# A change to a kernel

A Trainium2 kernel in raw Bass. Each change is traced through the code before it is run; then its result is given, and at the end why.

## The inputs

From the reference program:

~~~python
D_MODEL = 2048
BATCH = 1
SEQ = 256
DEPTH = 1
N_MIXERS = 2
HEAD_DIM = 128
GDN_QK_HEADS = D_MODEL // HEAD_DIM
GDN_V_HEADS = 2 * GDN_QK_HEADS
GDN_CONV = 4
GDN_CHUNK = 64
GDN_DQK = GDN_QK_HEADS * HEAD_DIM
GDN_DV = GDN_V_HEADS * HEAD_DIM
GDN_CONV_CH = 2 * GDN_DQK + GDN_DV
GDN_IN = GDN_CONV_CH + GDN_DV + 2 * GDN_V_HEADS
NSA_Q_HEADS = D_MODEL // HEAD_DIM
NSA_KV_HEADS = NSA_Q_HEADS // 4
NSA_GROUP = NSA_Q_HEADS // NSA_KV_HEADS
N_BRANCH = 3
CMP_LEN = 32
CMP_STRIDE = 16
SLC_LEN = 64
SLC_TOP = 16
WINDOW = 512
NSA_QBLOCK = 64
NSA_DQ = NSA_Q_HEADS * HEAD_DIM
NSA_DKV = NSA_KV_HEADS * HEAD_DIM
NSA_IN = NSA_DQ + 6 * NSA_DKV + NSA_Q_HEADS * N_BRANCH
_FF_RAW = -(-8 * D_MODEL // 3)
D_FF = -(-_FF_RAW // 256) * 256
ROPE_THETA = 10000.0
POS_OFFSET_MAX = 32768
LN_EPS = 1e-5
NORM_EPS = 1e-6
ALPHA_DN = (2 * DEPTH) ** 0.25
BETA_DN = (8 * DEPTH) ** -0.25
CHUNK = 64
CONV_WIDTH = D_MODEL
CONV_K = 3
SSM_WIDTH = D_MODEL // 2
SSM_GROUP = 16
SSM_STATE = 64
def setup_inputs(seed=0):
    out = dict(first_inputs(seed))
    for name, value in second_inputs(seed + 1).items():
        if name != "x":
            out[name + "_2"] = value
    return out
def setup_inputs(seed=0):
    import zlib
    import numpy as np
    out = dict(_drawn_inputs(seed))
    spreads = {}
    factors = {'mod_b': 4.884,
     'ln_b': 3.617,
     'gdn_norm_w': 3.353,
     'norm_g_2': 5.887,
     'a_re_2': 64.0,
     'a_im_2': 64.0,
     'log_dt_2': 64.0,
     'b_re_2': 64.0,
     'b_im_2': 64.0,
     'c_re_2': 64.0,
     'c_im_2': 64.0,
     'b_glu_2': 200.0,
     'final_g_2': 22.039,
     'd_skip_2': 4.817,
     'w_glu_2': 7.005,
     'w_out_b_2': 4.262}
    for name, (base, spread) in spreads.items():
        noise = np.random.default_rng([zlib.crc32(name.encode()), seed]).standard_normal(out[name].shape)
        drawn = base * np.exp(spread * noise) if base else spread * noise
        out[name] = __import__('jax').numpy.asarray(drawn.astype(out[name].dtype))
    for name, factor in factors.items():
        out[name] = (out[name] * factor).astype(out[name].dtype)
    return out
~~~

## The kernel

This version passes the check below. Parts that the changes do not touch are left out, as marked.

~~~python
import math
from contextlib import ExitStack
import concourse.bass as bass
import concourse.mybir as mybir
F32 = mybir.dt.float32
F32R = mybir.dt.float32r
ALU = mybir.AluOpType
ACT = mybir.ActivationFunctionType
P = 128
T = 256
TT = T // P
D = 2048
KD = D // P
NH = 32
NQK = 16
NIT = NQK // 2
VH = 4
GQ, GK, GV, GZ, GB, GA = 0, 2048, 4096, 8192, 12288, 12320
FF = 5632
KF = FF // P
PAIRS = 32
ALPHA = 2.0 ** 0.25
LN_EPS = 1e-5
EPS = 1e-6
LEVELS = (2, 4, 8, 16, 32)
BIG = -1.0e30
V_MODB, V_C, V_FG = 0, 96, 112
V_LNG, V_LNB, V_NG, V_CW2 = 128, 160, 192, 208
V_CW = 256
V_NW, V_BGLU, V_DSK = 512, 513, 521
V_ROWS = (128, 128, 128, 128, 17)
def order(*names):
    return {n: i + 1 for i, n in enumerate(names)}
PEO = order("ssq", "rows", "gram", "ktok", "t2", "x2", "tx2", "u2", "x4", "tx4", "u4", "x8",
            "tx8", "u8", "x16", "tx16", "u16", "x32", "tx32", "u32", "x64", "ux64", "v0", "md0", "s", "o0", "r",
            "qs", "v1", "o1", "md1")
VO = order("qn", "qkn", "dt", "lt", "lm", "at", "tc", "uc", *[f"{a}{s}" for s in LEVELS for a in ("x", "t")],
           "x64", "u64", "md0", "o0", "rhs1", "o1", "oz", "md1", "on", "og")
AO = order("rnq", "rn", "exp", "kg", "vtok", "z", *[f"u{s}" for s in LEVELS], "v0", "s", "qs", "v1", "qkv", "rstd")
GO = order("rowm")
LN_QSCALE = -0.5 * math.log(128.0)
N_VEC = 12
NCH = 24
N_GDN = NCH * (NIT + 1)
RING = 3
PAUSE = (3, 4, 23)
# ... lines 47 to 53 stand in the diff
CK_HYB = CK_FD + 8
CK_MIX = CK_HYB + 32
CK_GA = CK_MIX + 128
CK_GLU = CK_GA + 8
CK_TAIL = CK_GLU + 8
CK_LAST = CK_TAIL + 3 * 28
CK_O = CK_LAST + 20
CK_END = CK_O + 32
AHEAD = 3
W_GDN = 128 * (NIT + 1)
def out_chunk(t):
    if t < 8:
        return t // 2 % 2, 12 + 2 * (t // 4) + t % 2, t in (5, 7)
    return 2 + (t - 8) // 16, (t - 8) % 16, (t - 8) % 16 == 15
FIRST = [(g, 2 * c + i) for c in range(4) for g in range(3) for i in range(2)]
def chunk_of(g, n):
    return FIRST[n] if isinstance(g, int) and g == 0 else (n // 8, n % 8)
def gdn_bytes(g, n):
    return sum(32 if chunk_of(g, m)[0] == 0 else 16 for m in range(n % 4, n + 1, 4))
C_V, C_BG, C_CG, C_ZA, C_U, C_ZB, C_GA, C_GB = 0, 2048, 4096, 6144, 8192, 9216, 10240, 12288
MAGIC = 12582912.0
LN2_HI = 0.693359375
LN2_LO = math.log(2.0) - LN2_HI
TURN = (6.28125, 0.0019350051879882812, 2 * math.pi - 6.28125 - 0.0019350051879882812)
AO0 = 1
N_CST = 1 + 4 + 1 + 1 + 6
A0 = {"cond": 1, "vec": 3, "x0": 4, "x3": 7, "sp": 9, "eb": 10, "decay": 12, "tok": 15}
V0 = {"cw": 1, "gc": 2, "beta": 3}
MOD_SEQ = [c + 4 * i for c in range(4) for i in range(2)]
def opening_order():
    def mods(a, b):
        return [("mod", t) for t in range(a, b)]
    def chunk(n):
        return [("chunk", n)]
    def cols(s):
        return [("cols", s)]
    return [
        chunk(0) + mods(9, 11) + chunk(1) + mods(11, 12) + chunk(2) + cols(2) + chunk(3) + mods(12, 16)
        + chunk(4) + cols(3) + chunk(5) + mods(16, 18),
        chunk(6) + mods(18, 19) + chunk(7) + mods(19, 20) + chunk(8) + cols(4) + chunk(9) + mods(20, 24)
        + chunk(10) + cols(5) + chunk(11) + mods(24, 26),
        chunk(12) + mods(26, 28) + chunk(13) + cols(6) + chunk(14) + mods(28, 29) + chunk(15) + mods(29, 32) + cols(7)
# ... lines 96 to 98 left out
def loads_order():
    def beside(first, until, *at):
        return [x for t in range(first, until) for x in [("mod", t)] + [("chunk", n) for n, m in at if m == t]]
# ... lines 102 to 109 left out
def build(nc, A, out):
    ctx = ExitStack()
    with ctx:
        def sb(name, shape, dt=F32):
            return ctx.enter_context(nc.sbuf_tensor(name, shape, dt))
        def sem(name):
            return ctx.enter_context(nc.semaphore(name))
        ident = sb("ident", [P, P])
        ones = sb("ones", [P, P])
        mneg = sb("mneg", [P, P])
        m1t = sb("m1t", [P, P])
        masks = sb("masks", [P, 6, P])
        msk = {s: masks[:, i, :] for i, s in enumerate(LEVELS)}
        vc = sb("vc", [P, 640])
        cwv = vc[:, V_CW:V_CW + 256].rearrange("p (a t) -> p a t", a=4)
        identc = masks[:, 5, 0:64]
        pick2 = masks[0:2 * NH, 5, 64:64 + NH]
        modt = sb("modt", [P, 96])
        cst = sb("cst", [P, 4])
        sc1p = sb("sc1p", [P, KD])
        condt = sb("condt", [P, KD])
        x_at = nc.sbuf_base
        xT = sb("xT", [P, KD, T])
        h_at = nc.sbuf_base
        sb("hT", [P, KD, T])
        wr_at = nc.sbuf_base
        wr = sb("wr", [P, 10, 1024])
        ARENA = 31900
        arena_at = nc.sbuf_base
        arena = sb("arena", [P, ARENA])
        at = [0]
        def take(*shape):
            n = 1
            for s in shape:
                n *= s
            v = arena[:, at[0]:at[0] + n]
            at[0] += n
            assert at[0] <= ARENA, at
            names = "abcd"[:len(shape)]
            return v.rearrange(f"p ({' '.join(names)}) -> p {' '.join(names)}",
                               **{k: s for k, s in zip(names[:-1], shape[:-1])}) if len(shape) > 1 else v
        oT = take(NH, T)
        xtok = oT[:, 0:16, :].rearrange("p a b -> p (a b)").rearrange("p (t n) -> p t n", t=TT)
        vstage = oT[:, 16:19, :].rearrange("p a b -> p (a b)")[:, 0:640].rearrange("p (t n) -> p t n", t=5)
        mw = [take(4, 512) for _ in range(2)]
        acc = take(2, 512)
# ... lines 156 to 161 stand in the diff
        zt = take(8, P)
        Xb = take(8, P)
        tb_at = at[0]
        Tb = take(8, P)
        Xc = Xb.rearrange("p a b -> p (a b)")[:, 0:512].rearrange("p (n t) -> p n t", t=64)
        Ub = take(8, P)
        Tc, Uc = (Tb.rearrange("p a b -> p (a b)")[:, 512 * i:512 * (i + 1)].rearrange("p (n t) -> p n t", t=64)
                  for i in range(2))
        sqb = Xb.rearrange("p a b -> p (a b)")
        db_at = at[0]
        dTb = take(8, P)
        lTb = take(8, P)
        mod_at.append(at[0])
        aTb = take(8, P)
        vtok = take(8, P)
        kg_at = at[0]
        kg0 = take(VH, P)
        vn0 = take(VH, P)
        vn1, rhs1, ob, oz = kg0, vn0, dTb, lTb
        Sb = take(VH, P)
        rowm = take(VH, P)
        take(8)
        take(VH * P - 8)
        tk = take(7, NH)
        tkc = take(7, VH)
        cwc = take(4, 8)
        ssq = take(8)
        rstd = take(8)
        sel = rstd[:, 0:1]
# ... lines 191 to 197 stand in the diff
        cstage = gx[0:KD, 0, 0:P]
        alog = take(4)
        def over(name, byte, *shape):
            return nc.alloc_sbuf_tensor_at(name, [P, *shape], F32R, offset=byte)
        NWB = KD * 64
        wb = [nc.alloc_sbuf_tensor_at(f"wb{p}", [P, NWB], F32R, offset=arena_at + 4 * n)
              for p, n in (("h", tb_at), ("l", db_at))]
        def split(name, off, n):
            return [over(f"{name}{p}", arena_at + 4 * (off + i * n * T), n, T) for i, p in enumerate("hl")]
        ring = lambda i: wr[:, i, :].rearrange("p (k n) -> p k n", n=512)
        wraw = [ring(i) for i in range(4)]
        A1 = NH * T
        B1 = A1 + TT * D
        B2 = B1 + 8192
        o_s = [over("oh", x_at, NH, T), over("ol", arena_at, NH, T)]
        h_s = [over("hh", h_at, KD, T), over("hl", x_at, KD, T)]
        res = arena[:, A1:B1].rearrange("p (t n) -> p t n", t=TT)
        at[0] = 0
        hg_s = split("hg", 0, 4)
        take(8 * T)
        sg = take(4, T)
        hgt = take(4, T)
        lnb_at = at[0]
        xs = arena[:, 0:TT * D].rearrange("p (t n) -> p t n", t=TT)
        assert TT * D == lnb_at
        g_row, b_row = take(D), take(D)
        assert at[0] == A1
        at[0] = B2
        sqo = arena[:, B1:B1 + 512]
        sqj = arena[:, lnb_at:lnb_at + 1024]
        braw = [take(PAIRS, 32) for _ in range(2)]
        craw = [take(8, P) for _ in range(2)]
        bbar = [take(PAIRS, 32) for _ in range(2)]
        btmp = braw[1]
        araw = take(3, P)
        ldraw = sb("ldraw", [P, 2])
        prm = take(20, PAIRS)
        ga1_row = take(D)
        small_at = at[0]
        cols = take(3, KD)
        bst = take(TT, 4, 6)
        mv = take(TT, 2)
# ... lines 240 to 243 left out
        at[0] = -(-at[0] // 8) * 8
        wx_at = at[0]
# ... lines 246 to 249 left out
        flat = lambda pair, n: arena[:, n:n + D]
# ... lines 251 to 253 left out
        at[0] = 0
# ... lines 255 to 257 left out
        ya_at = at[0]
        yaT = take(KD, T)
        hq = [yaT[:, 4 * (3 - c):4 * (4 - c), :] for c in range(4)]
        assert at[0] <= A1
        at[0] = B1
# ... lines 263 to 266 left out
        cg_at = at[0]
# ... lines 268 to 273 left out
        m_at = at[0]
# ... lines 275 to 279 left out
        gb_at = at[0]
        ucur = [take(T) for _ in range(2)]
        assert at[0] <= small_at and gb_at + 4 * T <= small_at
# ... lines 283 to 290 left out
        at[0] = 0
        glu = take(8, T)
        gat = take(4, T)
        assert at[0] <= ya_at
        at[0] = gb_at
# ... lines 296 to 318 left out
        s_res = sem("s_res")
# ... lines 320 to 326 left out
        s_mc = sem("s_mc")
        s_sel = sem("s_sel")
        s_mw = [sem(f"s_mw{i}") for i in range(2)]
        s_hi = sem("s_hi")
        s_low = sem("s_low")
        s_pk = sem("s_pk")
        s_mt = sem("s_mt")
        s_h1, s_h2, s_h3 = sem("s_h1"), sem("s_h2"), sem("s_h3")
        s_wb1, s_wb2 = sem("s_wb1"), sem("s_wb2")
        s_cd = sem("s_cd")
        s_qk = sem("s_qk")
        s_sq1 = sem("s_sq1")
        s_ot = sem("s_ot")
        s_zh = sem("s_zh")
        s_zo = sem("s_zo")
        s_cv = sem("s_cv")
        s_acc = sem("s_acc")
        s_pe = sem("s_pe")
        s_v = sem("s_v")
        s_a = sem("s_a")
        s_g = sem("s_g")
        s_cst = sem("s_cst")
        s_p0 = sem("s_p0")
        s_a0 = sem("s_a0")
        s_v0 = sem("s_v0")
        s_vv, s_aa, s_gg = sem("s_vv"), sem("s_aa"), sem("s_gg")
        s_ev = sem("s_ev")
        s_hg = sem("s_hg")
        s_mv = sem("s_mv")
        s_rs = sem("s_rs")
        s_xn = sem("s_xn")
        s_tr = sem("s_tr")
        s_hx = sem("s_hx")
        s_hn = sem("s_hn")
        s_x2 = sem("s_x2")
        s_sq = sem("s_sq")
        s_bc = sem("s_bc")
        s_bd = sem("s_bd")
        s_be = sem("s_be")
        s_fin = sem("s_fin")
        s_half = sem("s_half")
        s_mid = sem("s_mid")
        s_pw = sem("s_pw")
        s_fg = sem("s_fg")
        s_late = sem("s_late")
        s_fa = sem("s_fa")
        s_sg = sem("s_sg")
        s_hc = sem("s_hc")
        s_lc = sem("s_lc")
        s_ck = sem("s_ck")
        s_oh = sem("s_oh")
        s_os = sem("s_os")
        s_hm = sem("s_hm")
        s_ht = sem("s_ht")
        s_dn = sem("s_dn")
        s_raw = sem("s_raw")
        s_craw = [sem(f"s_craw{i}") for i in range(2)]
        s_braw = sem("s_braw")
        s_pp = sem("s_pp")
        s_ap = sem("s_ap")
        s_vx = sem("s_vx")
        s_vp = sem("s_vp")
        s_ut = sem("s_ut")
        s_zr = sem("s_zr")
        s_uz = sem("s_uz")
        s_rr = sem("s_rr")
        s_rb = sem("s_rb")
        s_hu = sem("s_hu")
        s_hv = sem("s_hv")
        s_cg = sem("s_cg")
        s_vo = sem("s_vo")
        s_vf = sem("s_vf")
        s_tp = sem("s_tp")
        s_co = sem("s_co")
        s_bf = sem("s_bf")
        s_bg = sem("s_bg")
        s_za = sem("s_za")
        s_ya = sem("s_ya")
        s_cur = sem("s_cur")
        s_tab = sem("s_tab")
        s_xp = sem("s_xp")
        s_h = sem("s_h")
        s_yp = sem("s_yp")
        s_yt = sem("s_yt")
        s_gate = sem("s_gate")
        s_gel = sem("s_gel")
        s_glu = sem("s_glu")
        s_yg = sem("s_yg")
        s_yl = sem("s_yl")
        s_yah = sem("s_yah")
# ... lines 417 to 434 left out
        w_in = A["gdn_w_in"][0].rearrange("(k p) n -> p k n", p=P)
        mod_w = A["mod_w"][0].rearrange("(k p) n -> p k n", p=P)
        w_out = A["gdn_w_out"][0].rearrange("(k p) n -> p k n", p=P)
        w_in2 = A["w_in_2"][0].rearrange("(k p) n -> p k n", p=P)
        w_oa = A["w_out_a_2"][0].rearrange("(k p) n -> p k n", p=P)
        w_ob = A["w_out_b_2"][0].rearrange("(k p) n -> p k n", p=P)
        w_glu = A["w_glu_2"][0].rearrange("(k p) n -> p k n", p=P)
        w_o = A["w_o_2"][0].rearrange("(k p) n -> p k n", p=P)
        w_gu = A["ffn_w_gu"][0].rearrange("(k p) n -> p k n", p=P)
        w_down = A["ffn_w_down"][0].rearrange("(k p) n -> p k n", p=P)
        block = ctx.enter_context(nc.Block())
        @block.sync
        def _(sp):
            def mod_load(t):
# ... lines 449 to 451 left out
                sp.dma_start(wm[t % 6], mod_w[:, k:k + 4, ch * 512:(ch + 1) * 512]).then_inc(s_mod[t % 6], 16)
# ... lines 453 to 461 left out
            for t in range(9):
                mod_load(t)
                if t == 3:
                    sp.dma_start(xtok, A["x"][0].rearrange("(t p) n -> p t n", p=P)).then_inc(s_x, 16)
# ... lines 466 to 482 left out
            def load(j, per, c, src):
                if isinstance(j, int) and c < 4:
                    sp.wait_ge(s_low, N_GDN + c + 1)
                sp.wait_ge(s_lc, j * per + (c + 1))
                sp.dma_start(wraw[c % 4], src).then_inc(s_w[c % 4], 16)
            def loads(j, per, c, w, first, n, cols=0):
                for t in range(n):
                    src = w[:, 2 * t:2 * t + 2, first:]
                    load(j, per, c + t, src[:, :, bass.ds(cols, 512)])
# ... lines 492 to 494 left out
                        load(j, per, c + 2 * n + t, w_down[:, bass.ds(k * 4 + 2 * t, 2), n * 512:(n + 1) * 512])
            for half in range(2):
                for g in range(2):
                    loads(0, 0, 4 * half + 2 * g, w_out[:, 24 + 4 * half:28 + 4 * half, :], 512 * g, 2)
            for g in range(2):
                loads(0, 0, 8 + 16 * g, w_out, 512 * (g + 2), 16)
            loads(0, 0, CK_FF, w_gu, 0, 8)
            loads(0, 0, CK_FF + 8, w_gu, FF, 8)
            with sp.Fori(0, KF // 4 - 1) as j:
                loads(j, 24, CK_FB, w_gu, 512, 8, j * 512)
                loads(j, 24, CK_FB + 8, w_gu, FF + 512, 8, j * 512)
                down_loads(j, 24, CK_FB + 16, j)
            down_loads(0, 0, CK_FD, KF // 4 - 1)
            with sp.Fori(0, 2) as j:
                loads(j, 16, CK_HYB, w_in2, C_U, 8, j * 512)
                loads(j, 16, CK_HYB + 8, w_in2, C_ZB, 8, j * 512)
            with sp.Fori(0, 4) as j:
                for g, col in enumerate((C_V, C_CG, C_ZA, C_BG)):
                    loads(j, 32, CK_MIX + 8 * g, w_in2, col, 8, j * 512)
            loads(0, 0, CK_GA, w_in2, C_GA, 8)
            for i in range(2):
                loads(0, 0, CK_GLU + 4 * i, w_glu, 512 * i, 4)
            for n in range(4):
                c = CK_TAIL + 28 * n
                loads(0, 0, c, w_in2, C_GB + 512 * n, 8)
                loads(0, 0, c + 8, w_oa, 512 * n, 8)
                loads(0, 0, c + 16, w_ob, 512 * n, 4)
                if n < 3:
                    loads(0, 0, c + 20, w_in2, C_GA + 512 * (n + 1), 8)
            for g in range(4):
                loads(0, 0, CK_O + 8 * g, w_o, 512 * g, 8)
            for i, (t, half) in enumerate(((0, 0), (0, 1), (1, 1))):
                sp.wait_ge(s_fin, i + 1)
                cols = slice(1024 * half, 1024 * half + 1024)
                sp.dma_start(out[0, t * P:(t + 1) * P, cols], res[:, t, cols]).then_inc(s_out, 16)
            sp.wait_ge(s_out, 32 * TT)
        @block.gpsimd
        def _(pool):
            link, restart = chain(pool, s_gg)
            def mod_load(base, t):
                pool.wait_ge(s_acc, base + (t - 1))
                k = t % 4
# ... lines 537 to 544 stand in the diff
                nc.gpsimd.tensor_tensor(wl[c % RING][:], wraw[c % 4], wh[c % RING][:].bitcast(F32), ALU.subtract)\
                    .then_inc(s_low, 1)
            link(nc.gpsimd.memset(ident[:], 0.0))
            nc.gpsimd.affine_select(out=ident[:], in_=ident[:], compare_op=ALU.not_equal, fill=1.0, base=0,
                                    pattern=[[-1, P]], channel_multiplier=1).then_inc(s_cst, 1)
            with nc.allow_non_contiguous_dma("gate weights"):
                pool.dma_start(wba.rearrange("p (k n) -> p k n", k=KD), w_in[:, :, GB:GB + 64]).then_inc(s_wba, 16)
                pool.dma_start(alog[0:NH, 0:1], A["gdn_a_log"].rearrange("a h -> h a")).then_inc(s_wba, 16)
                pool.dma_start(alog[0:NH, 1:2], A["gdn_dt_bias"].rearrange("a h -> h a")).then_inc(s_wba, 16)
            nc.gpsimd.memset(ones[:], 1.0).then_inc(s_cst, 1)
            for c, v in enumerate((EPS, LN_EPS, LN_QSCALE, 1.0)):
                nc.gpsimd.memset(cst[:, c:c + 1], v).then_inc(s_cst, 1)
            link(nc.gpsimd.memset(mneg[:], 0.0))
            nc.gpsimd.affine_select(out=mneg[:], in_=mneg[:], compare_op=ALU.is_ge, fill=BIG, base=0,
                                    pattern=[[1, P]], channel_multiplier=-1).then_inc(s_cst, 1)
            for s, m in [(1, m1t)] + list(msk.items()):
                link(nc.gpsimd.memset(m[:], 0.0))
                nb = P // (2 * s)
                half = m[:].rearrange("p (b two s) -> p b two s", two=2, s=s)
                v = half[:, :, 1, :] if s == 1 else half[:, :, 0, :]
                lo, hi = (0, 0) if s == 1 else (s, 2 * s - 1)
                link(nc.gpsimd.memset(v, 1.0))
                link(nc.gpsimd.affine_select(out=v, in_=v, compare_op=ALU.is_ge, fill=0.0, base=-lo,
                                             pattern=[[-2 * s, nb], [0, s]], channel_multiplier=1))
                nc.gpsimd.affine_select(out=v, in_=v, compare_op=ALU.is_ge, fill=0.0, base=hi,
                                        pattern=[[2 * s, nb], [0, s]], channel_multiplier=-1).then_inc(s_cst, 1)
            def batch(it, last=False):
                restart()
                rows = gcT[0:2 * NH, 0:P].unsqueeze(1).broadcast_to([2 * NH, VH, P])
                pick = pick2[:, bass.ds(it * VH, VH)].unsqueeze(2).broadcast_to([2 * NH, VH, P])
                nc.gpsimd.tensor_tensor(rowm[0:2 * NH], rows, pick, ALU.mult).then_inc(s_g, 1)
                for t in range(1, 22):
                    if t == 5:
                        pool.wait_ge(s_v, it * len(VO) + VO["lm"])
                    low(it + 1, t + 2)
                    if last:
                        if t in (6, 10):
                            mod_load(LATE, 2 + (t - 6) // 4)
                        if t == 18:
                            late_load(4)
                    elif t >= 6 and t % 2 == 0 and t <= 16:
                        mod_load(it * 8 + 32, t // 2 - 1)
                if not last:
                    for t in range(RING):
                        low(it + 2, t)
                        if t < 2:
                            mod_load(it * 8 + 40, t)
            gcT = gx[:, 3, :]
            pool.wait_ge(s_low, 4 + 21)
            pool.wait_ge(s_v0, V0["gc"])
            for t in range(21, NCH):
                low(0, t)
            for t in range(RING):
                low(1, t)
            pool.wait_ge(s_md, 32)
            for t in range(2):
                mod_load(32, t)
            with pool.Fori(0, NIT - 1) as j:
                batch(j)
# ... lines 604 to 611 stand in the diff
                pool.dma_start(araw[0:PAIRS, 0, :], A["a_re_2"][0].rearrange("(r g) p -> r (g p)", g=2)).then_inc(s_raw, 16)
                pool.dma_start(araw[0:PAIRS, 1, :], A["a_im_2"][0].rearrange("(r g) p -> r (g p)", g=2)).then_inc(s_raw, 16)
# ... lines 614 to 627 stand in the diff
                        pool.dma_start(braw[c][64 * g:64 * g + 64, :, 16 * g:16 * g + 16],
                                       A[f"b_{nm}_2"][0].rearrange("(r g) p c -> g p r c", g=2)[g]).then_inc(s_braw, 16)
            def tables(j, q):
                p = bass.ds(j * 8 + q, 1)
                c, s = (tabs[q % 2][:, i, :].rearrange("p (a b) -> p a b", a=16) for i in range(2))
                ta, tb_ = (ptmp[:, i, :].rearrange("p (a b) -> p a b", a=16) for i in range(2))
                big = lambda e: e[:, p, :].squeeze(1).unsqueeze(2).broadcast_to([P, 16, 16])
                small = lambda e: e[:, p, :].squeeze(1).unsqueeze(1).broadcast_to([P, 16, 16])
                tt = nc.gpsimd.tensor_tensor
                pool.wait_ge(s_tab, j * 8 + (q + 1))
                pool.wait_ge(s_h, j * 8 + (q + 1))
                tt(c, big(E16r), small(E1r), ALU.mult)
                link(tt(ta, big(E16i), small(E1i), ALU.mult))
                tt(s, big(E16r), small(E1i), ALU.mult)
                link(tt(tb_, big(E16i), small(E1r), ALU.mult))
                tt(c, c, ta, ALU.subtract)
                tt(s, s, tb_, ALU.add).then_inc(s_tab, 1)
            def row_load(dst, src, sem):
                pool.dma_start(dst, src.unsqueeze(0).broadcast_to([P, D])).then_inc(sem, 16)
            pool.wait_ge(s_ck, CK_FF + 4)
            row_load(g_row, A["ln_g"][0, 0], s_bc)
            row_load(b_row, A["ln_b"][0, 0], s_bc)
            row_load(g2_row, A["ln_g"][0, 1], s_bd)
            pool.wait_ge(s_ev, 5)
            row_load(b2_row, A["ln_b"][0, 1], s_bd)
            def powers():
                cs, sn, ta, tb_ = (prm[:, n, :] for n in (14, 8, 10, 11))
                tt = nc.gpsimd.tensor_tensor
                for er, ei in (early_powers[0:2], early_powers[2:4]):
                    link(nc.gpsimd.memset(er[:, :, 0:1], 1.0))
                    link(nc.gpsimd.memset(ei[:, :, 0:1], 0.0))
                    n = 1
                    while n < 16:
                        w = lambda x: x.unsqueeze(2).broadcast_to([P, PAIRS, n])
                        t0, t1 = (btmp[:, :, 8 * i:8 * i + n] for i in range(2))
                        link(tt(t0, er[:, :, 0:n], w(cs), ALU.mult))
                        link(tt(t1, ei[:, :, 0:n], w(sn), ALU.mult))
                        link(tt(er[:, :, n:2 * n], t0, t1, ALU.subtract))
                        link(tt(t0, er[:, :, 0:n], w(sn), ALU.mult))
                        link(tt(t1, ei[:, :, 0:n], w(cs), ALU.mult))
                        link(tt(ei[:, :, n:2 * n], t0, t1, ALU.add))
                        link(tt(ta, sn, sn, ALU.mult))
# ... lines 670 to 678 left out
            nc.gpsimd.tensor_copy(arena[:, 0:2048], early).then_inc(s_pw, 1)
# ... lines 680 to 699 left out
            row_load(fg_row, A["final_g_2"], s_be)
        @block.tensor
        def _(pe):
            def tr(dst, src):
                n = src.shape[0]
                return nc.tensor.transpose(dst, src, ident[0:n, 0:n])
# ... lines 706 to 752 left out
            def gchunk(g, c):
                first_g = isinstance(g, int) and g == 0
# ... lines 755 to 818 left out
            for c in range(4):
# ... lines 820 to 823 left out
                for kind, n in OPENING[c]:
                    if kind == "chunk":
                        gchunk(0, n)
                    elif kind == "mod":
# ... lines 828 to 834 left out
            def delta(it):
# ... lines 836 to 875 left out
                def block(bank, half, i):
                    col = 512 * (i // 4) + 64 * (i % 4)
                    return bank[64 * half:64 * half + 64, col:col + 64]
# ... lines 879 to 883 left out
                def flip_blocks(bank, src, at):
                    for n in range(8):
                        for b in range(2):
                            r = slice(64 * b, 64 * b + 64)
                            m = nc.tensor.matmul(block(bank, b, slot(n)), src[r, at(n), :], ident[r, r],
# ... lines 889 to 908 left out
                V("at")
# ... lines 910 to 912 left out
                for s in LEVELS:
# ... lines 914 to 920 left out
                    for b, n in each_block():
                        half, i = crossed(s, b, n)
                        r = slice(64 * half, 64 * half + 64)
# ... lines 924 to 955 left out
                def mod_flip(i):
                    pe.wait_ge(s_acc, it * 8 + 36 + 4 * i)
# ... lines 958 to 1059 left out
            for t in range(CK_FF):
# ... lines 1061 to 1063 left out
                elif t == 8:
                    pe.wait_ge(s_ev, 1)
                elif t == 24:
# ... lines 1067 to 1092 left out
                if t == 22:
                    pe.wait_ge(s_acc, LATE + 8)
# ... lines 1095 to 1106 left out
            def flip(n, p, src, bank):
                pe.wait_ge(s_xn, 5 * n + p + 1)
                for k in range(*PIECES[p]):
                    for h in range(TT):
                        m = tr(bank[:, k % 4 * T + h * P:k % 4 * T + (h + 1) * P], src[:, h, k * P:(k + 1) * P])
# ... lines 1112 to 1116 left out
            flip(0, 0, res, pd[0])
            flip(0, 1, res, pd[0])
            pe.wait_ge(s_ap, 9)
            flip(0, 2, res, pd[1])
            def normed(n, t, src, bank):
                if t == 2:
                    flip(n, 3, src, bank)
                if t == 4:
                    pe.wait_ge(s_hx, 5 * n + 2)
                    flip(n, 4, src, pd[0])
# ... lines 1127 to 1146 left out
            tgroup(0, 0, CK_FF, pg[0], h_s, 8, lambda t: normed(0, t, res, pg[1]))
# ... lines 1148 to 1199 left out
            def flip_tokens(src):
                for k in range(4):
                    for h in range(TT):
                        m = tr(pg[1][:, k * T + h * P:k * T + (h + 1) * P], halves(fl(src))[:, h, k * P:(k + 1) * P])
# ... lines 1204 to 1279 left out
        def _(act):
            link, restart = chain(act, s_aa)
            a = nc.scalar.activation
            act.dma_start(cstage, A["c"][0].rearrange("(r c) -> r c", c=P)).then_inc(s_c, 16)
            with nc.allow_non_contiguous_dma("small vectors"):
                rows = []
                def vrow(col, src):
                    n = src.shape[0]
                    tile, r = col // P, col % P
                    assert r + n <= P
                    rows.append((vstage[r:r + n, tile, :], src))
                one = lambda a: a.rearrange("(r c) -> r c", c=P)
                vrow(V_MODB, one(A["mod_b"][0]))
                vrow(V_C, one(A["c"][0]))
                vrow(V_FG, one(A["final_g_2"]))
                vrow(V_LNG, A["ln_g"][0].rearrange("a (r c) -> (a r) c", c=P))
                vrow(V_LNB, A["ln_b"][0].rearrange("a (r c) -> (a r) c", c=P))
                vrow(V_NG, one(A["norm_g_2"][0]))
                vrow(V_CW2, A["conv_w_2"][0].rearrange("a (r c) -> (a r) c", c=P))
                cw = A["gdn_conv_w"][0].rearrange("a (r c) -> (a r) c", c=P)
                vrow(V_CW, cw[0:P, :])
                vrow(V_CW + P, cw[P:2 * P, :])
                vrow(V_NW, A["gdn_norm_w"])
                vrow(V_BGLU, one(A["b_glu_2"][0]))
                vrow(V_DSK, A["d_skip_2"][0].rearrange("(r a) c -> r (a c)", r=8))
                assert len(rows) == N_VEC
                for dst, src in rows:
                    act.dma_start(dst, src).then_inc(s_vec, 16)
# ... lines 1308 to 1356 left out
            def gate_tokens():
                act.wait_ge(s_p0, 8)
                at = lambda t: pd[0][:, 512 + t * NH:512 + (t + 1) * NH]
                a(tk[:, 0:5, :].rearrange("p a b -> p (a b)"), pd[0][:, 512:512 + 5 * NH], ACT.Copy).then_inc(s_a0, 1)
                a(tk[:, 5, :], at(4), ACT.Copy, scale=-1.0).then_inc(s_a0, 1)
                a(tk[:, 6, :], at(5), ACT.Copy).then_inc(s_a0, 1)
            def tap(g, grp):
                if isinstance(g, int) and g == 0:
# ... lines 1365 to 1367 left out
                for n in range(4):
                    a(pend[:, grp * 4 + n, :], pg[grp][:, n * T:(n + 1) * T], ACT.Copy,
                      scale=cwc[:, 3, grp * 4 + n:grp * 4 + n + 1]).then_inc(s_cv, 1)
            def z_out(g, half):
                first_g = isinstance(g, int) and g == 0
                if half == 0 and not first_g:
# ... lines 1374 to 1376 left out
                cut = slice(512 * half, 512 * half + 512)
                a(zpend.rearrange("p a b -> p (a b)")[:, cut], (pd[1] if first_g else pg[0])[:, cut], ACT.Copy)\
                    .then_inc(s_zo, 1)
            def silu_qk(g):
                act.wait_ge(s_cd, g * 2 + 1)
                a(qk.rearrange("p a b -> p (a b)"), pend[:, 0:4, :].rearrange("p a b -> p (a b)"), ACT.Silu).then_inc(s_qk, 1)
            def silu_v(g):
                act.wait_ge(s_cd, g * 2 + 2)
                a(vT.rearrange("p a b -> p (a b)"), pend[:, 4:8, :].rearrange("p a b -> p (a b)"), ACT.Silu).then_inc(s_a, 1)
# ... lines 1386 to 1492 left out
            def beside(j, taps=True):
                steps = delta(j, taps)
                for t in range(1, 24):
# ... lines 1496 to 1499 left out
                    elif taps:
# ... lines 1501 to 1508 left out
                    if isinstance(j, int) and j == NIT - 2 and t in OUT_EARLY:
# ... lines 1510 to 1522 left out
            def stream(j, per, c, n, events={}):
                for t in range(n):
                    if not (isinstance(j, int) and c + t + AHEAD >= CK_END):
# ... lines 1526 to 1588 left out
            def gates(j, per, c, it):
                used(j, per, c)
                if not isinstance(it, int):
# ... lines 1592 to 1608 left out
            def squares_2(n):
                t, i = n // 2, n % 2
                act.wait_ge(s_x2, n + 1)
                link(a(sqr, res[:, t, 1024 * i:1024 * (i + 1)], ACT.Square, accum_out=ssq2[:, t, i:i + 1]))
# ... lines 1613 to 1652 left out
            def out_ga(j, per, c):
                used(j, per, c)
                if not isinstance(j, int):
# ... lines 1656 to 1681 left out
            def squares_o(g):
                act.wait_ge(s_x3, g + 1)
                for t in range(TT):
                    link(a(sqo, res[:, t, 512 * g:512 * (g + 1)], ACT.Square, accum_out=ssq2[:, t, g:g + 1]))
                act.sem_inc(s_sq, 1)
                for t in range(TT):
                    link(a(ssq1[:, t:t + 1], ssq2[:, t, g:g + 1], ACT.Identity, scale=1.0 / D,
                           bias=ssq1[:, t:t + 1] if g else cst[:, 0:1]))
            def inverse_o(t):
                act.wait_ge(s_x3, 4 + t)
                link(a(sqo, res[:, t, 1536:2048], ACT.Square, accum_out=ssq2[:, t, 3:4]))
                link(a(rs[:, t:t + 1], ssq2[:, t, 3:4], ACT.Ln, scale=1.0 / D, bias=ssq1[:, t:t + 1]))
                a(rs[:, t:t + 1], rs[:, t:t + 1], ACT.Exp, scale=-0.5).then_inc(s_rs, 1)
            restart()
            stream(0, 0, CK_O, 32, {8 * g + 12: (lambda g=g: squares_o(g)) for g in range(3)})
            for t in range(TT):
                inverse_o(t)
            act.wait_ge(s_rs, 8)
            act.wait_ge(s_fg, 3)
            a(res[:, 1, 0:1024], res[:, 1, 0:1024], ACT.Copy, scale=rs[:, 1:2]).then_inc(s_fa, 1)
            act.wait_ge(s_fa, 1)
            act.dma_start(out[0, P:T, 0:1024], res[:, 1, 0:1024]).then_inc(s_out, 16)
        @block.vector
        def _(dve):
            v = nc.vector
            link, restart = chain(dve, s_vv)
            stt = v.scalar_tensor_tensor
            def mod_column(s):
                dve.wait_ge(s_cs, s + 1)
                i = 4 * MOD_SEQ[s]
                v.tensor_tensor(modt[:, i:i + 4], pd[0][:, 0:4], vc[:, V_MODB + i:V_MODB + i + 4], ALU.add)\
                    .then_inc(s_mc, 1)
            def hidden_first(c):
                dve.wait_ge(s_mc, 2 * c + 2)
                v.tensor_scalar(sc1p[:, 4 * c:4 * c + 4], modt[:, KD + 4 * c:KD + 4 * c + 4], 1.0, None, ALU.add)\
                    .then_inc(s_mt, 1)
                dve.wait_ge(s_mt, c + 1)
                if c == 0:
                    dve.wait_ge(s_a0, A0["x3"])
                for k in range(4 * c, 4 * c + 4):
                    m = v.tensor_scalar(xT[:, k, :], xT[:, k, :], sc1p[:, k:k + 1], modt[:, k:k + 1], ALU.mult, ALU.add)
                m.then_inc(s_h1, 1)
            def hidden_low(c):
                dve.wait_ge(s_h2, c + 1)
                x4, h4, l4 = (b[:, 4 * c:4 * c + 4, :].rearrange("p a b -> p (a b)") for b in (xT, h_s[0], h_s[1]))
                v.tensor_tensor(l4, x4, h4.bitcast(F32), ALU.subtract).then_inc(s_h3, 1)
            def first_low(n):
                dve.wait_ge(s_hi, n + 1)
                v.tensor_tensor(wl[n % RING][:], wraw[n % 4], wh[n % RING][:].bitcast(F32), ALU.subtract)\
                    .then_inc(s_low, 1)
            def mod_half(base, t, half):
                if half == 0:
                    dve.wait_ge(s_mw[t % 2], base * 8 + (16 * (t // 2 + 1) - 8 * 32))
                for k in range(2 * half, 2 * half + 2):
# ... lines 1736 to 1742 stand in the diff
                        m = stt(out=dst, in0=src, scalar=condt[:, kk:kk + 1], in1=dst,
                                op0=ALU.mult, op1=ALU.add)
                    if k < 3:
                        link(m)
                if half == 1:
                    m.then_inc(s_acc, 1)
                    dve.wait_ge(s_acc, base + t + 1)
            def gate_weights():
                dve.wait_ge(s_wb1, 1)
                for w in range(2):
                    m = v.tensor_tensor(gate_cols(wb[1][:], w), gate_cols(wba, 1 - w), gate_cols(wb[0][:].bitcast(F32), w),
                                        ALU.subtract)
                m.then_inc(s_wb2, 1)
            dve.sem_inc(s_low, 4)
            dve.sem_inc(s_acc, 32)
            dve.wait_ge(s_cst, 1)
            v.tensor_reduce(sel, ident[:].rearrange("p (a b) -> p a b", b=32)[:, :, 0], mybir.AxisListType.X, ALU.add)\
                .then_inc(s_sel, 1)
            restart()
            dve.wait_ge(s_a0, A0["vec"])
            link(v.tensor_copy(cwc[:, :, 0:2], cwv[:, :, 0:2]))
            link(v.tensor_copy(cwc[:, :, 2:4], cwv[:, :, 16:18]))
            v.tensor_copy(cwc[:, :, 4:8], cwv[:, :, 32:36]).then_inc(s_v0, 1)
            mod_column(0)
            gate_weights()
            dve.wait_ge(s_cst, N_CST)
            v.tensor_copy(m1t[64:P, 0:64], m1t[64:P, 64:P])
            v.tensor_copy(identc[0:64], ident[0:64, 0:64])
            v.tensor_copy(identc[64:P], ident[64:P, 64:P])
            for n in range(2):
                v.tensor_copy(pick2[NH * n:NH * (n + 1)], ident[NH * n:NH * (n + 1), NH * n:NH * (n + 1)])
            link(v.tensor_copy(masks[64:P, 0:5, 0:64], masks[64:P, 0:5, 64:P]))
            mod_column(1)
            for c in range(4):
                hidden_first(c)
                first_low(6 * c)
                hidden_low(c)
                first_low(6 * c + 1)
                first_low(6 * c + 2)
                if c < 3:
                    first_low(6 * c + 3)
# ... lines 1784 to 1788 left out
            def conv(g, grp):
                for sh in range(1, 4):
                    if sh == 1:
                        dve.wait_ge(s_cv, g * 8 + 4 * grp + 4)
                    for n in range(4):
                        tile = grp * 4 + n
                        m = stt(out=pend[:, tile, sh:T], in0=pg[grp][:, n * T:(n + 1) * T - sh],
                                scalar=cwc[:, 3 - sh, tile:tile + 1], in1=pend[:, tile, sh:T],
# ... lines 1797 to 1826 left out
            def delta(it, mods):
# ... lines 1828 to 1917 left out
                if isinstance(it, int) and it == NIT - 2:
# ... lines 1919 to 1937 left out
            def mods(base, t):
                for half in (0, 1) if t == 0 else (t,) if 2 <= t < 16 else ():
                    mod_half(base, half // 2, half % 2)
            def iteration(j):
                steps = delta(j, True)
                for t in range(18):
# ... lines 1944 to 1953 left out
                    if isinstance(j, int) and t == 16:
# ... lines 1955 to 1964 left out
            def stream(j, per, c, n, events={}):
                for t in range(n):
                    if not (isinstance(j, int) and c + t + AHEAD >= CK_END):
# ... lines 1968 to 1974 left out
            for t in range(18):
# ... lines 1976 to 1978 left out
                if t % 2 == 0 and t < 16:
                    mod_half(LATE, t // 4, t // 2 % 2)
# ... lines 1981 to 2000 left out
            def stats(g):
                for t in range(TT):
                    link(v.bn_stats(bst[:, t, g, :], res[:, t, 512 * g:512 * (g + 1)]))
            def stats_last(t):
                link(v.bn_stats(bst[:, t, 3, :], res[:, t, 1536:2048]))
                v.bn_aggr(mv[:, t, :], bst[:, t].rearrange("p a b -> p (a b)")).then_inc(s_mv, 1)
            def normalise(dst, p):
                k0, k1 = PIECES[p]
                cut = slice(P * k0, P * k1)
                for t in range(TT):
                    m = v.tensor_scalar(dst[:, t, cut], res[:, t, cut], mv[:, t, 0:1], rs[:, t:t + 1], ALU.subtract,
                                        ALU.mult)
                m.then_inc(s_xn, 1)
            def parts(dst, k, src):
                link(v.tensor_copy(fl(dst[0][:, k, :]), fl(src)))
                return v.tensor_tensor(fl(dst[1][:, k, :]), fl(src), fl(dst[0][:, k, :]).bitcast(F32), ALU.subtract)
# ... lines 2017 to 2083 left out
            def beside(t):
                if t == 3:
                    factors()
                if t in LATE_AT:
                    mod_half(LATE, LATE_AT[t] // 2, LATE_AT[t] % 2)
# ... lines 2089 to 2095 left out
                elif 16 <= t < 24:
                    advance(angle_steps, 7)
                elif t == 24:
                    advance(angle_steps, 1000)
                elif 25 <= t < 37:
                    advance(input_steps, 4)
                elif t == 37:
                    advance(input_steps, 1000)
                g, _, last = out_chunk(t)
                if last:
                    used(0, 0, t)
                    if g == 0:
                        dve.wait_ge(s_ap, 1)
                        dve.wait_ge(s_res, 16)
                    scaled(g, pg[g % 2], ga1_row)
                    part = res[:, :, 512 * g:512 * (g + 1)]
# ... lines 2112 to 2116 left out
            for t in range(TT):
# ... lines 2118 to 2121 left out
                bank, part = halves(pg[1])[:, t, :], res[:, t, 1536:2048]
# ... lines 2123 to 2127 left out
            for p in range(3):
                normalise(res, p)
# ... lines 2130 to 2132 left out
            normalise(res, 3)
            low(0, 0, CK_FF - 1 + AHEAD)
            split_up(0, 2, first_tmp, 4, 6)
            def first_rest():
                split_up(0, 2, first_tmp, 6, 8)
                normalise(res, 4)
            def carry(c):
# ... lines 2140 to 2142 left out
                part = res[:, :, 512 * c:512 * (c + 1)]
# ... lines 2144 to 2156 left out
            def down(j, per, c, n):
                used(j, per, c)
                scaled(n, pd[n % 2], ga2_row)
                part = res[:, :, 512 * n:512 * (n + 1)]
# ... lines 2161 to 2181 left out
            for t in range(TT):
# ... lines 2183 to 2186 left out
                bank, part = halves(pd[1])[:, t, :], res[:, t, 1536:2048]
# ... lines 2188 to 2203 left out
            def x2_step(n):
                t, i = n // 4, n // 2 % 2
                part, cut = res[:, t, 1024 * i:1024 * (i + 1)], slice(1024 * i, 1024 * (i + 1))
# ... lines 2207 to 2356 left out
            def out_o(g):
                used(0, 0, CK_O + 8 * g + 7)
                part = res[:, :, 512 * g:512 * (g + 1)]
                v.tensor_tensor(part, part, halves(pd[g % 2]), ALU.add).then_inc(s_x3, 1)
            def weigh(g):
                dve.wait_ge(s_sq, g + 1)
                dve.wait_ge(s_be, 16)
                part = res[:, :, 512 * g:512 * (g + 1)]
# ... lines 2365 to 2367 left out
            for t in range(TT):
# ... lines 2369 to 2372 left out
                v.tensor_tensor(res[:, t, 1536:2048], res[:, t, 1536:2048], halves(pd[1])[:, t, :], ALU.add).then_inc(s_x3, 1)
            def scaled_out(t, cols):
                return v.tensor_scalar(res[:, t, cols], res[:, t, cols], rs[:, t:t + 1], None, ALU.mult)
            dve.wait_ge(s_fg, 3)
            for t in range(TT):
# ... lines 2378 to 2381 left out
                stt(out=res[:, t, 1536:2048], in0=res[:, t, 1536:2048], scalar=rs[:, t:t + 1], in1=fg_row[:, 1536:2048],
                    op0=ALU.mult, op1=ALU.mult).then_inc(s_fin, 1)
_INS = ["x", "c", "mod_w", "mod_b", "ln_g", "ln_b", "ffn_w_gu", "ffn_w_down", "gdn_w_in", "gdn_conv_w", "gdn_a_log",
# ... lines 2385 to 2401 left out
~~~

## The check

Each version is built for the chip and then run in the instruction-level simulator with its race detector on. The run must end, and the outputs must be finite and agree with the reference within bounds. A version can fail by a data race, a semaphore race, a deadlock, NaN or inf, wrong values, a read of memory that it has not written, or a refusal by the build. The simulator fills memory that was never written with NaN and refuses most reads of bytes that still belong to an earlier tile.

## Change 1, to the kernel above

~~~diff
--- before.py
+++ after.py
@@ -47,7 +47,8 @@
 PIECES = ((0, 2), (2, 4), (4, 8), (8, 12), (12, 16))
 FIRST_PAUSE = (1, 4, 23)
 LATE = NIT * 8 + 24
-LATE_AT = {2: 8, 3: 9, 5: 10, 6: 11, 9: 12, 10: 13, 13: 14, 14: 15}
+LATE_AT = {1: 8, 3: 9, 12: 10, 14: 11, 16: 12, 17: 13, 18: 14, 20: 15}
+LATE_IN = (0, 1, 2, 1)
 CK_FF = 40
 CK_FB = CK_FF + 16
 CK_FD = CK_FB + 24 * (KF // 4 - 1)
@@ -156,6 +157,7 @@
         mod_at = [at[0] + 2048 * i for i in range(3)]
         pend = take(8, T)
         zpend = take(VH, T)
+        qkv = arena[:, at[0]:at[0] + 8 * T].rearrange("p (a b) -> p a b", b=T)
         qk = take(4, T)
         vT = take(VH, T)
         zxb = arena[:, at[0]:at[0] + 16 * P].rearrange("p (a b) -> p a b", b=P)
@@ -191,7 +193,7 @@
         bT = take(T)
         aT = take(T)
         wba = arena[:, kg_at:kg_at + 1024]
-        late = [x.rearrange("p a b -> p (a b)").rearrange("p (k n) -> p k n", n=512) for x in (pend, zxb)]
+        late = [x.rearrange("p a b -> p (a b)").rearrange("p (k n) -> p k n", n=512) for x in (pend, zxb, qkv)]
         late_acc = aTb.rearrange("p a b -> p (a b)")[:, 0:512]
         wm = [arena[:, o:o + 2048].rearrange("p (k n) -> p k n", n=512) for o in mod_at] + mw
         gx = take(4, T)
@@ -537,8 +539,8 @@
                 pool.dma_start(mw[t % 2], mod_w[:, 4 * k:4 * k + 4, bass.ds(base * 128 + (t // 4) * 512, 512)])\
                     .then_inc(s_mw[t % 2], 16)
             def late_load(t):
-                pool.wait_ge(s_acc, LATE + (t - 1))
-                pool.dma_start(late[t % 2], mod_w[:, 4 * (t - 4):4 * (t - 4) + 4, LATE * 128 + 512:LATE * 128 + 1024])\
+                pool.wait_ge(s_acc, LATE + (4 if t < 7 else 6))
+                pool.dma_start(late[LATE_IN[t - 4]], mod_w[:, 4 * (t - 4):4 * (t - 4) + 4, LATE * 128 + 512:LATE * 128 + 1024])\
                     .then_inc(s_mw[t % 2], 16)
             def low(g, c):
                 pool.wait_ge(s_hi, g * NCH + (c + 1))
@@ -604,8 +606,9 @@
             batch(NIT - 1, True)
             restart()
             pool.wait_ge(s_v, NIT * len(VO))
+            pool.dma_start(res, A["x"][0].rearrange("(t p) n -> p t n", p=P)).then_inc(s_res, 16)
             late_load(5)
-            pool.dma_start(res, A["x"][0].rearrange("(t p) n -> p t n", p=P)).then_inc(s_res, 16)
+            late_load(6)
             for m in braw + craw:
                 link(nc.gpsimd.memset(m, 0.0))
             with nc.allow_non_contiguous_dma("small parameters"):
@@ -614,14 +617,13 @@
                 pool.dma_start(ldraw[0:PAIRS, :], A["log_dt_2"][0].rearrange("(r g) -> r g", g=2)).then_inc(s_raw, 16)
                 for c, nm in ((1, "im"), (0, "re")):
                     for g in range(2):
-                        if g == 1:
-                            late_load(7 - c)
                         for i in range(4):
                             pool.wait_ge(s_ck, 4 + 8 * (1 - c) + 4 * g + i)
                             q = 32 * i + 16 * g
                             pool.dma_start(craw[c][q:q + 16, :, 64 * g:64 * g + 64],
                                            A[f"c_{nm}_2"][0].rearrange("(t i g) c p -> i g c t p", i=4, g=2)[i, g])\
                                 .then_inc(s_craw[c], 16)
+                late_load(7)
                 for c, nm in enumerate(("re", "im")):
                     for g in range(2):
                         pool.wait_ge(s_ck, 20 + 2 * c + g)
@@ -1736,7 +1738,7 @@
                     kk = (t % 4) * 4 + k
                     behind = isinstance(base, int) and base == LATE and t >= 4
                     dst = late_acc if behind else acc[:, (t // 4) % 2, :]
-                    src = (late if behind else mw)[t % 2][:, k, :]
+                    src = (late[LATE_IN[t - 4]] if behind else mw[t % 2])[:, k, :]
                     if kk == 0:
                         m = v.tensor_scalar(dst, src, condt[:, kk:kk + 1], None, ALU.mult)
                     else:
~~~

### Trace

**Step 1. Hunks in order.**
- `LATE_AT` moves the late half-tiles to slots 1, 3, 12, 14, 16, 17, 18, 20. `LATE_IN = (0, 1, 2, 1)` is new.
- `qkv` is a view of 8*T columns over `qk` and `vT`.
- `late` gains `qkv` as its third buffer.
- `late_load`: the threshold on `s_acc` becomes LATE+4 for t < 7 and LATE+6 for t = 7. The destination is `late[LATE_IN[t - 4]]`. The semaphore stays `s_mw[t % 2]`.
- After the last batch, the `res` DMA goes before `late_load(5)`, and `late_load(6)` follows at once.
- The `late_load(7 - c)` calls inside the `craw` loops go; `late_load(7)` now follows those loops.
- `mod_half` reads through `LATE_IN`.

**Step 2. Shapes and addresses.** `oT` is 0..8192, `mw` 8192..12288, `acc` 12288..13312. If nothing unseen sits between, `pend` is 13312..15360, `zpend` 15360..16384, `qkv` 16384..18432, and `zxb` (16*P = 2048, covering `zt` and `Xb`) 18432..20480. Each late view is 2048 columns, reshaped to 4 by 512, which matches the DMA source of 4 k-rows by 512. Three distinct buffers, no growth of the arena. In `mod_half` the conditional evaluates `LATE_IN[t - 4]` only when `behind` holds, so t is 4..7 and the index 0..3. Tiles 4, 5, 6, 7 read `pend`, `zxb`, `qkv`, `zxb`, the same as the loads write.

**Step 3. Does the `res` DMA now overwrite `mw` too soon?** `res` is arena A1..B1 = 8192..12288, exactly the two `mw` buffers. The old order put it behind `late_load(5)`, which waited for `s_acc` LATE+4. Now it comes first. However, `late_load(4)` in the last batch at t == 18 now waits for LATE+4 itself on the same queue. `s_acc` starts at 32, and `m.then_inc(s_acc, 1)` fires once per tile, so LATE+4 = 92 means tiles 0 to 3 have been read out of `mw`. The vector loop does those at `mod_half(LATE, t // 4, t // 2 % 2)`, ending at slot 14. That later threshold covers the move.

**Step 4. Could the stronger wait in `late_load(4)` lock up?** Tiles 2 and 3 need pool loads at t = 6 and 10, both earlier than t = 18. Slot 14 of the vector loop needs none of pool's steps beyond 18 in the printed lines. Nothing printed forms a cycle.

**Step 5. Reuse of `zxb` by load 7.** Load 7 overwrites what tile 5 reads. `s_acc` is LATE+5 after tile 4 and LATE+6 after tile 5, and `late_load(7)` waits for LATE+6. Tile 5's second half is at slot 14 (`14: 11`), so the overwrite is ordered.

**Step 6. Progress around load 7.** Pool reaches it after the wait for `s_ck` at 4 + 8 + 4 + 3 = 19. The vector engine first wants load 7 at slot 18, and tile 7 ends at slot 20. The stream has a lead of `AHEAD = 3`, so chunk 18 should not depend on that slot's late tile. PE waits for `s_acc` LATE+8 at t == 22, after slot 20. The exact place of the `s_ck` increment and of the vector engine's stream wait is left out, but the visible order is forward.

**Step 7. Is `qkv` free when load 6 writes it?** `qk` and `vT` feed the delta steps. Load 6 comes after `pool.wait_ge(s_v, NIT * len(VO))`, the end of the last delta on the vector engine, whose results depend on the transposes and products of those tiles. Other tenants of 16384..18432 in this phase would be in left-out lines; no printed view shows one before tile 6 is read. The `braw` and `craw` memsets begin at B2 = 20480, just after `zxb`.

**Step 8. The semaphores of the loads.** `mod_half` waits with `dve.wait_ge(s_mw[t % 2], base * 8 + (16 * (t // 2 + 1) - 8 * 32))`. With LATE = 88 the base is 704 - 256 = 448.
- t = 2: `s_mw[0]` at 480.
- t = 4: `s_mw[0]` at 496.
- t = 6: `s_mw[0]` at 512.
- t = 5 and 7: `s_mw[1]` at 496 and 512.

On `s_mw[1]`, load 5 follows LATE+4 (tile 3, so load 3 is complete), and load 7 follows LATE+6 (tile 5, so load 5 is complete). One load at a time is in flight there.

On `s_mw[0]`, load 4 follows LATE+4, so load 2 is complete. The question is whether load 6 is held until load 4 has landed. Before the change it waited for LATE + (6 - 1) = LATE+5, the end of tile 4, which itself waited for load 4. Now `LATE + (4 if t < 7 else 6)` gives LATE+4, which pool already met before issuing load 4. It adds nothing.

**Step 9. Does anything else between loads 4 and 6 order them?** Pool's sequence from load 4 is: batch steps 18 to 21 with their `low` calls, `restart()`, the wait for `s_v` at NIT*len(VO), the `res` DMA, load 5, load 6. The `s_v` increments come from the vector engine's delta, and the first instruction that waits for load 4 is `mod_half(LATE, 4, 0)`, now at slot 1 of the output chunks (`1: 8`), which is after the last delta. So reaching that `s_v` value does not show load 4 complete. The `low` calls wait for `s_hi`, which concerns weight chunks. Loads 5 and `res` signal other semaphores and pool does not wait for them. No printed line orders load 6 after load 4's completion.

Both loads are on the gpsimd queue, but that does not order their completions. The Trainium skill, on its DMA page, says that each participating engine posts its own +1, that engines finish independently, and that two DMAs in flight sharing one semaphore can let a wait for the first pass on increments of the second.

By hand: `s_mw[0]` stands at 480. Load 4 has posted 12 of its 16, giving 492. Load 6's faster engines post 4, giving 496. The vector engine's wait for 496 passes with four engines' shares of `pend` still missing. `mod_half(LATE, 4, 0)` then reads `pend` beside load 4's writes. In the likely timing load 4 lands long before, so the values could be right, but the wait at 496 can be met by increments of two different DMAs.

**Step 10. Weighing.** Addresses, the `res` move, the reuse of `zxb` and the progress of the slots hold up on the printed lines. The fault is load 6 sharing `s_mw[0]` with a load 4 that nothing has confirmed. It does not depend on timing for a detector that checks ordering, and the data race on `pend` follows only through that wait. The forecast is a semaphore race on `s_mw[0]`; less likely, the detector names the unordered access to `pend` as a data race.

Verdict before the run: it fails with a semaphore race (chance of passing: 10 in 100).

### Result

The version failed with a semaphore race.

~~~text
SemaphoreRace: DVE (I-19253) waits for semaphore $120 s_mw0 >= 496, which can be met by Pool (I-1867) (incremented it to 496) and also by Pool (I-1880) (incremented it to 512): on hardware the wait may pass after either.
~~~

## Trying a fix

Steps 8 and 9 found this fault: the DVE wait for `s_mw0` >= 496 belongs to tile 4. Pool I-1867 is load 4, bringing 496; I-1880 is load 6, bringing 512. Load 6 needs load 4's landing confirmed first.

~~~diff
--- before.py
+++ after.py
@@ -609,4 +609,5 @@
             pool.dma_start(res, A["x"][0].rearrange("(t p) n -> p t n", p=P)).then_inc(s_res, 16)
             late_load(5)
+            pool.wait_ge(s_mw[0], LATE * 8 + 16 * 3 - 8 * 32)
             late_load(6)
             for m in braw + craw:
~~~

The wait is 704 + 48 - 256 = 496, so load 6's increments follow all those the DVE wait counts. It needs only load 4, already issued, so it adds no cycle. Restoring LATE+5 instead would hold load 6 until tile 4 ends, after `factors()` in slot 3. The remaining risk is a hidden fault: a reader of `qkv` still unordered with load 6, or a stall around load 7. Chance of passing: 84 in 100.

The patched version passed the check.

The pass confirms that load 6, held until `s_mw[0]` reaches 496, removes the race, and that the run ends without a deadlock; the patched version was not run on a chip. It is a cure. It gives up the overlap of loads 4 and 6, and Pool's later parameter loads wait too. Restoring LATE+5 was not run. Loads 5 and 7 need no mend: LATE+6 orders them.

## Why change 1 failed

A wait for the first DMA's count on a semaphore that two DMAs share is safe only if the second DMA's increments are ordered after the wait, or after the increments it counted. Before the change, load 6 waited for `LATE + (t - 1)`, LATE+5, the end of tile 4, which the vector engine reaches only after its wait for load 4.

The rule comes from the message and the DMA page of the Trainium skill. A chip could read part of `pend` stale if the loads overlap; not run.

The trace in hindsight. The forecast was right. Steps 8 and 9 decided it, and they hold: the threshold LATE+4 "adds nothing" for load 6, and no printed wait on Pool between the two loads shows load 4 landed. Step 10's less likely outcome, a data race on `pend`, was not what the checker named. Steps 6 and 7 rested partly on left-out lines (the stream's waits and other tenants of the `qkv` bytes). The patched version keeps the slots, the buffers and the thresholds on `s_acc`, so its pass supports both steps in the simulator.

To carry over. When a change loosens the wait before a DMA, check whether the old threshold also proved that the previous DMA on the same semaphore had landed; if it did, and a reader waits for the previous DMA's count without the later one's, the later DMA needs that wait, something else that puts its increments after the counted ones or after the wait that counts them, or a semaphore of its own.
